# A change to a kernel

A Trainium2 kernel in Tile. Each change is traced through the code before it is run; then its result is given, and at the end why.

## The inputs

From the reference program:

~~~python
D_MODEL = 1024
BATCH = 1
SEQ = 256
DEPTH = 1
ATTN_HEADS = 8
HEAD_DIM = D_MODEL // 16
ATTN_WIDTH = ATTN_HEADS * HEAD_DIM
ROPE_DIM = HEAD_DIM // 4
ROPE_THETA = 500000.0
MOBA_BLOCK = 256
MOBA_TOP_K = 3
QUERY_CHUNK = 64
POOL_WINDOWS = (2, 4, 8, 16)
POOL_GROUPS = len(POOL_WINDOWS)
POOL_WIDTH = D_MODEL // 2
POOL_GROUP_DIM = POOL_WIDTH // POOL_GROUPS
N_BRANCHES = 2
IN_WIDTH = 3 * ATTN_WIDTH + POOL_WIDTH + N_BRANCHES * D_MODEL
D_FF = 2816
CONV_WIDTH = 3
EPS = 1e-6
NEG_INF = -1e30
kernel_name = "hybrid_moba_pool_convffn"
_drawn_inputs = setup_inputs
def setup_inputs(seed: int = 0) -> dict:
    key = jax.random.key(seed)
    ks = jax.random.split(key, 17)
    L = DEPTH
    f32 = jnp.float32
    def nrm(k, shape, scale):
        return jax.random.normal(k, shape, f32) * scale
    return {
        "x": nrm(ks[0], (BATCH, SEQ, D_MODEL), 1.0),
        "norm_mix_g": 1.0 + nrm(ks[1], (L, D_MODEL), 0.02),
        "w_in": nrm(ks[2], (L, D_MODEL, IN_WIDTH), D_MODEL ** -0.5),
        "b_gate": nrm(ks[3], (L, N_BRANCHES * D_MODEL), 0.1),
        "q_norm_g": 1.0 + nrm(ks[4], (L, HEAD_DIM), 0.02),
        "k_norm_g": 1.0 + nrm(ks[5], (L, HEAD_DIM), 0.02),
        "w_pool": nrm(ks[6], (L, POOL_GROUPS, POOL_GROUP_DIM, POOL_GROUP_DIM), POOL_GROUP_DIM ** -0.5),
        "pool_scale": 1.0 + nrm(ks[7], (L, POOL_WIDTH), 0.1),
        "w_branch_attn": nrm(ks[8], (L, ATTN_WIDTH, D_MODEL), ATTN_WIDTH ** -0.5),
        "w_branch_pool": nrm(ks[9], (L, POOL_WIDTH, D_MODEL), POOL_WIDTH ** -0.5),
        "w_out": nrm(ks[10], (L, D_MODEL, D_MODEL), D_MODEL ** -0.5),
        "norm_ffn_g": 1.0 + nrm(ks[11], (L, D_MODEL), 0.02),
        "w_up": nrm(ks[12], (L, D_MODEL, 2 * D_FF), D_MODEL ** -0.5),
        "conv_w": nrm(ks[13], (L, CONV_WIDTH, 2 * D_FF), CONV_WIDTH ** -0.5),
        "conv_b": nrm(ks[14], (L, 2 * D_FF), 0.02),
        "w_down": nrm(ks[15], (L, D_FF, D_MODEL), D_FF ** -0.5),
    }
def setup_inputs(seed=0):
    import zlib
    import numpy as np
    out = dict(_drawn_inputs(seed))
    spreads = {}
    factors = {'norm_mix_g': 4.839,
     'b_gate': 3.091,
     'q_norm_g': 8.0,
     'k_norm_g': 8.0,
     'norm_ffn_g': 4.003,
     'conv_b': 4.211}
    for name, (base, spread) in spreads.items():
        noise = np.random.default_rng([zlib.crc32(name.encode()), seed]).standard_normal(out[name].shape)
        drawn = base * np.exp(spread * noise) if base else spread * noise
        out[name] = __import__('jax').numpy.asarray(drawn.astype(out[name].dtype))
    for name, factor in factors.items():
        out[name] = (out[name] * factor).astype(out[name].dtype)
    return out
~~~

## The kernel

This version passes the check below. Lines that stand in the diff are not repeated here, as marked.

~~~python
from contextlib import ExitStack
import concourse.bass as bass
import concourse.tile as tile
from concourse import mybir
from concourse.masks import make_identity
from concourse._compat import with_exitstack
F32 = mybir.dt.float32
F32R = mybir.dt.float32r
AF = mybir.ActivationFunctionType
ALU = mybir.AluOpType
AX = mybir.AxisListType
P = 128
S = 256
NT = S // P
D = 1024
KD = D // P
H = 8
DH = 64
AW = H * DH
KA = AW // P
PW = 512
NG = 4
WINDOWS = (2, 4, 8, 16)
FF = 2816
KF = FF // P
ROPE = 16
HALF = ROPE // 2
EPS = 1e-6
NEG = -1e30
CH = 2048
C_FFN = 0
C_BG = C_FFN + KD
C_PS = C_BG + 2 * KD
C_CW = C_PS + NG
C_CB = C_CW + 3 * 2 * KF
C_QG = C_CB + 2 * KF
C_KG = C_QG + DH
C_COS = C_KG + DH
# ... lines 39 to 44 stand in the diff
    nc = tc.nc
    const = ctx.enter_context(tc.tile_pool(name="const", bufs=1))
    raw_p = ctx.enter_context(tc.tile_pool(name="raw", bufs=4))
    whi_p = ctx.enter_context(tc.tile_pool(name="whi", bufs=4))
    wlo_p = ctx.enter_context(tc.tile_pool(name="wlo", bufs=4))
# ... lines 50 to 93 stand in the diff
    nc.gpsimd.memset(mask, 0.0)
    nc.gpsimd.affine_select(out=mask[:, 1:3, :], in_=mask[:, 1:3, :], compare_op=ALU.is_ge, fill=NEG,
                            base=0, pattern=[[0, 2], [-1, P]], channel_multiplier=1)
# ... lines 97 to 155 stand in the diff
        q2 = tmp.tile([P, H, DH], F32, tag="q2", bufs=1, name=f"q2_{name}{t}")
        nc.scalar.activation(q2, p3, AF.Square, scale=r)
        nc.vector.scalar_tensor_tensor(qg, p3, r, g, ALU.mult, ALU.mult)
        ss = tmp.tile([P, H], F32, tag="ss", name=f"ss_{name}{t}")
        nc.vector.tensor_reduce(ss, q2, axis=AX.X, op=ALU.add)
# ... lines 161 to 177 stand in the diff
        flat = qg.rearrange("p h d -> p (h d)")
# ... lines 179 to 196 stand in the diff
        for k in range(KD):
            sl = slice(k * 256 + c * P, k * 256 + (c + 1) * P)
            mm3(ps[:, 0:S], (hi[:, sl], lo[:, sl]), (xhi[:, k, :], xlo[:, k, :]), k == 0, k == KD - 1)
        return ps
    poolh = act.tile([P, NG, S], F32R, tag="poolh", name="poolh")
    pooll = act.tile([P, NG, S], F32R, tag="pooll", name="pooll")
    PAD = 16
    def pool_group(g, ps):
        w = WINDOWS[g]
        u = tmp.tile([P, PAD + S], F32, tag="pu", name=f"pu{g}")
        nc.gpsimd.memset(u[:, 0:PAD], 0.0)
        nc.vector.tensor_tensor(u[:, PAD:], ps[:, 0:S], R1, ALU.mult)
        cur, step = u, 1
        while step < w:
            nxt = tmp.tile([P, PAD + S], F32, tag=f"pw{step % 3}", bufs=2, name=f"pw{g}_{step}")
# ... lines 212 to 240 stand in the diff
            rows = slice(j * DH, (j + 1) * DH)
            nc.tensor.matmul(ps[:, j, 0:S], qT[rows, hp, P:S], kT[rows, hp, :], start=True, stop=True)
            nc.tensor.matmul(ps[:, j, S:S + P], qT[rows, hp, 0:P], kT[rows, hp, 0:P], start=True, stop=True)
        sm = tmp.tile([P, 2, 3 * P], F32, tag="sm", name=f"sm{hp}")
        nc.vector.tensor_tensor(sm, ps[:, :, 0:3 * P],
                                mask.rearrange("p a b -> p (a b)")[:, None, :].to_broadcast([P, 2, 3 * P]), ALU.add)
        mx = tmp.tile([P, 2, 2], F32, tag="mx", name=f"mx{hp}")
        nc.vector.tensor_reduce(mx[:, 1, :], sm[:, :, 0:S], axis=AX.X, op=ALU.max)
        nc.vector.tensor_reduce(mx[:, 0, :], sm[:, :, S:3 * P], axis=AX.X, op=ALU.max)
        nc.vector.tensor_scalar(mx, mx, -(DH ** -0.5), None, op0=ALU.mult)
# ... lines 251 to 269 stand in the diff
            h = 2 * hp + j
            cs = slice(h * DH, (h + 1) * DH)
            nc.tensor.matmul(pov[:, 0, j, :], pT[:, j, S:3 * P], vn[:, 0, cs], start=True, stop=True)
            nc.tensor.matmul(pov[:, 1, j, :], pT[:, j, 0:P], vn[:, 0, cs], start=True, stop=False)
# ... lines 274 to 309 stand in the diff
        for k in range(4):
# ... lines 311 to 406 stand in the diff
def _layout(np, x, norm_mix_g, w_in, b_gate, q_norm_g, k_norm_g, w_pool, pool_scale, w_branch_attn,
            w_branch_pool, w_out, norm_ffn_g, w_up, conv_w, conv_b, w_down):
    def cols(v):
        return v.reshape(-1, P).T
    def every(v):
        return np.broadcast_to(v.reshape(1, -1), (P, v.size))
    w_in = w_in[0]
    wqkv = _tiles(np, w_in[:, :3 * AW], 512).reshape(3, P, 2, CH).transpose(0, 2, 1, 3).reshape(6, P, CH)
    wpg = _tiles(np, w_in[:, 3 * AW:], 256).reshape(-1, P, CH)
    up = w_up[0].reshape(D, 2, KF, P).transpose(0, 2, 1, 3).reshape(D, 2 * FF)
    f = np.float32
    inv = np.power(f(500000.0), -(np.arange(HALF, dtype=f) / f(HALF))).astype(f)
    ang = np.arange(S, dtype=f)[:, None] * inv[None, :]
    cos, sin = np.cos(ang).astype(f), np.sin(ang).astype(f)
    cc = np.concatenate([cos, cos], 1).reshape(NT, P, ROPE).transpose(1, 0, 2).reshape(P, -1)
    ss = np.concatenate([-sin, sin], 1).reshape(NT, P, ROPE).transpose(1, 0, 2).reshape(P, -1)
    par = np.concatenate([cols(norm_ffn_g[0]), cols(b_gate[0]), cols(pool_scale[0]),
                          cols(conv_w[0]), cols(conv_b[0]),
                          every(q_norm_g[0]), every(k_norm_g[0]), cc, ss], axis=1)
    return {
        "xT": x[0].T.reshape(KD, P, S).transpose(1, 0, 2),
        "gmix": cols(norm_mix_g[0]),
        "par": par,
        "wqkv": wqkv,
        "wpg": wpg,
        "wpool": w_pool[0].transpose(1, 0, 2).reshape(P, NG * P),
        "wba": _tiles(np, w_branch_attn[0], 512).reshape(2, P, CH),
        "wbp": _tiles(np, w_branch_pool[0], 512).reshape(2, P, CH),
        "wout": _tiles(np, w_out[0], 256).reshape(4, P, CH),
        "wup": _tiles(np, up, 256).reshape(KF, P, CH),
        "wdn": w_down[0].reshape(KF // 2, 2, P, D).transpose(0, 2, 1, 3).reshape(KF // 2, P, CH),
    }
def kernel(**inputs):
    import numpy as np
    import concourse.bacc as bacc
    from concourse.bass_utils import run_bass_kernel_spmd
    nc = bacc.Bacc("TRN2", target_bir_lowering=False, num_devices=1)
    arrays, args = {}, []
    for name, a in _layout(np, **{k: np.asarray(v) for k, v in inputs.items()}).items():
        a = np.ascontiguousarray(a)
        arrays[f"in_{name}"] = a
        args.append(nc.dram_tensor(f"in_{name}", a.shape, mybir.dt.from_np(a.dtype), kind="ExternalInput").ap())
    args.append(nc.dram_tensor("out_T", (P, KD, S), F32, kind="ExternalOutput").ap())
    with tile.TileContext(nc) as tc:
        hybrid_layer_kernel(tc, *args)
    r = run_bass_kernel_spmd(nc, [arrays], core_ids=[0])
    got = r.results[0]["out_T"]
    return np.ascontiguousarray(got.transpose(2, 1, 0).reshape(1, S, D))
~~~

## The check

Each version is built for the chip and then run in the instruction-level simulator with its race detector on. The run must end, and the outputs must be finite and agree with the reference within bounds. A version can fail by a data race, a semaphore race, a deadlock, NaN or inf, wrong values, a read of memory that it has not written, or a refusal by the build. The simulator fills memory that was never written with NaN and refuses most reads of bytes that still belong to an earlier tile. Tile gives a tile its slot at its first write; tiles of one tag take their slots in the order in which the code first writes them, while other ready work may be reordered; a deadlock over slots is found when the kernel is built. The race detector takes semaphore waits and drains, with what follows from them, as order. Queue order serves between TensorE's matmuls and transposes, except in the row-tile case below; on another engine it does not order a compute instruction's write after an earlier compute instruction's read, whatever the distance. It also counts as data races, when nothing orders them, two engines on one PSUM bank and 32-partition quadrant, reads included; two matmuls from different row tiles of one tiling mode into one bank and quadrant; and two Pool instructions in which different Q7 cores both read or both write the same 16 partitions, the cores being counted from each operand's start partition. A wait on an engine's compute instruction covers its earlier compute instructions. Most reads of SBUF or PSUM bytes last written under another tensor's name are refused, padding included.

## Change 1, to the kernel above

~~~diff
--- before.py
+++ after.py
@@ -39,6 +39,7 @@
 C_SIN = C_COS + NT * ROPE
 C_END = C_SIN + NT * ROPE
 LAG = 3
+WARM = 12
 @with_exitstack
 def hybrid_layer_kernel(ctx: ExitStack, tc: tile.TileContext, xT_d, gmix_d, par_d, wqkv_d, wpg_d,
                         wpool_d, wba_d, wbp_d, wout_d, wup_d, wdn_d, out_d):
@@ -50,44 +51,100 @@
     act = ctx.enter_context(tc.tile_pool(name="act", bufs=1))
     mm = ctx.enter_context(tc.tile_pool(name="mm", bufs=4, space=bass.MemoryType.PSUM))
     ps2 = ctx.enter_context(tc.tile_pool(name="ps2", bufs=2, space=bass.MemoryType.PSUM))
+    mixer = ExitStack()
+    tmp = mixer.enter_context(tc.tile_pool(name="tmp", bufs=2))
     def bank(name):
         return mm.tile([P, 512], F32, tag="mm", name=name)
-    def split(hi, lo, src, scale=None):
+    def high(hi, src, scale=1.0):
+        nc.scalar.activation(hi, src, AF.Copy, scale=scale)
+    def low(lo, hi, src, scale=None):
         if scale is None:
-            nc.scalar.activation(hi, src, AF.Copy)
             nc.vector.tensor_tensor(lo, src, hi.bitcast(F32), ALU.subtract)
         else:
-            nc.scalar.activation(hi, src, AF.Copy, scale=scale)
             nc.vector.scalar_tensor_tensor(lo, src, scale, hi.bitcast(F32), ALU.mult, ALU.subtract)
-    def weights(src, name, parts=1, shape=None, n=CH):
-        raw = raw_p.tile([P, CH], F32, tag="raw", name=f"raw_{name}")
-        hi = whi_p.tile([P, CH], F32R, tag="whi", name=f"hi_{name}")
-        lo = wlo_p.tile([P, CH], F32R, tag="wlo", name=f"lo_{name}")
-        step = n // parts
-        for i in range(parts):
-            sl = slice(i * step, (i + 1) * step)
-            nc.sync.dma_start(out=raw[:, sl], in_=src[:, sl])
-        for i in range(parts):
-            sl = slice(i * step, (i + 1) * step)
-            split(hi[:, sl], lo[:, sl], raw[:, sl])
-        return hi, lo
     def mm3(out, st, mv, start, stop, **kw):
         (sh, sl), (mh, ml) = st, mv
         nc.tensor.matmul(out, sh, mh, start=start, stop=False, **kw)
         nc.tensor.matmul(out, sh, ml, start=False, stop=False, **kw)
         nc.tensor.matmul(out, sl, mh, start=False, stop=stop, **kw)
-    mixer = ExitStack()
-    tmp = mixer.enter_context(tc.tile_pool(name="tmp", bufs=2))
+    order = [("q", wqkv_d[c]) for c in range(2)] + [("k", wqkv_d[2 + c]) for c in range(2)]
+    order += [("v", wqkv_d[4 + c]) for c in range(2)] + [("p", wpg_d[c]) for c in range(2)]
+    order += [("g", wpg_d[2 + c]) for c in range(KD)] + [("pool", wpool_d)]
+    order += [("bp", wbp_d[c]) for c in range(2)] + [("ba", wba_d[c]) for c in range(2)]
+    order += [("o", wout_d[c]) for c in range(4)]
+    for i in range(KF):
+        order.append(("up", wup_d[i]))
+        if i >= LAG and (i - LAG) % 2 == 0:
+            order.append(("dn", wdn_d[(i - LAG) // 2]))
+    order += [("dn", wdn_d[c]) for c in range((KF - LAG + 1) // 2, KF // 2)]
+    raws, his, los = {}, {}, {}
+    loaded = [0]
+    def load(parts=1, between=None):
+        c = loaded[0]
+        if c == len(order):
+            return
+        loaded[0] += 1
+        name, src = order[c]
+        n = src.shape[-1]
+        raws[c] = raw_p.tile([P, CH], F32, tag="raw", name=f"raw_{name}{c}")
+        cuts = [i * n // parts for i in range(parts + 1)] if isinstance(parts, int) else parts
+        for i in range(len(cuts) - 1):
+            if between:
+                between(i)
+            nc.sync.dma_start(out=raws[c][:, cuts[i]:cuts[i + 1]], in_=src[:, cuts[i]:cuts[i + 1]])
+    pieces = []
+    for c, (name, src) in enumerate(order):
+        n, parts = src.shape[-1], 4 if name == "q" else 2 if src.shape[-1] == CH else 1
+        pieces += [(c, slice(i * n // parts, (i + 1) * n // parts), i == 0, i == parts - 1) for i in range(parts)]
+    at = [0, 0]
+    def next_high():
+        if at[0] < len(pieces):
+            c, sl, first, _ = pieces[at[0]]
+            at[0] += 1
+            if first:
+                his[c] = whi_p.tile([P, CH], F32R, tag="whi", name=f"hi_{order[c][0]}{c}")
+                los[c] = wlo_p.tile([P, CH], F32R, tag="wlo", name=f"lo_{order[c][0]}{c}")
+            high(his[c][:, sl], raws[c][:, sl])
+    def next_low():
+        if at[1] < at[0]:
+            c, sl, _, last = pieces[at[1]]
+            at[1] += 1
+            low(los[c][:, sl], his[c][:, sl], raws[c][:, sl])
+            if last:
+                load()
+    def ahead():
+        next_high()
+        next_low()
+    used = [0]
+    def chunk(name):
+        c = used[0]
+        used[0] += 1
+        assert order[c][0] == name and all(p[0] > c for p in pieces[at[1]:]), (name, order[c][0])
+        return his[c], los[c]
+    ones = const.tile([P, P], F32, name="ones")
+    nc.vector.memset(ones, 1.0)
     gmix = const.tile([P, KD], F32, name="gmix")
     nc.scalar.dma_start(out=gmix, in_=gmix_d)
     xT = act.tile([P, KD, S], F32, name="xT")
     xhi = act.tile([P, KD, S], F32R, tag="xhi", name="xhi")
     xlo = act.tile([P, KD, S], F32R, tag="xlo", name="xlo")
     par = const.tile([P, C_END], F32, name="par")
+    scrap = const.tile([P, 1], F32, name="scrap")
+    nc.scalar.activation(scrap, ones[:, 0:1], AF.Copy)
+    XC = ([0, 512, 1024, 2048], [0, 1024, 2048])
+    for c in range(2):
+        def with_x(i):
+            sl = slice(4 * c + XC[c][i] // 512, 4 * c + XC[c][i + 1] // 512)
+            nc.sync.dma_start(out=xT[:, sl, :], in_=xT_d[:, sl, :])
+        load(XC[c], with_x)
+    nc.scalar.dma_start(out=par, in_=par_d)
+    load(2)
+    load()
+    warm = bank("ps_warm")
+    for i in range(WARM):
+        nc.tensor.matmul(warm[:, 0:P], ones, ones, start=True, stop=True)
     ident = const.tile([P, P], F32, name="ident")
     make_identity(nc, ident)
-    ones = const.tile([P, P], F32, name="ones")
-    nc.gpsimd.memset(ones, 1.0)
     mhalf = const.tile([P, H], F32, name="mhalf")
     nc.gpsimd.memset(mhalf, -0.5)
     mask = const.tile([P, 3, P], F32, name="mask")
@@ -97,59 +154,50 @@
     rcnt = const.tile([P, 16], F32, name="rcnt")
     nc.gpsimd.iota(rcnt, pattern=[[1, 16]], base=1, channel_multiplier=0,
                    allow_small_or_imprecise_dtypes=True)
+    ssum = tmp.tile([P, S], F32, tag="ssum", bufs=1, name="ssum")
+    for k in range(KD):
+        high(xhi[:, k, :], xT[:, k, :], gmix[:, k:k + 1])
+        low(xlo[:, k, :], xhi[:, k, :], xT[:, k, :], gmix[:, k:k + 1])
+        ahead()
+        if k == 0:
+            nc.gpsimd.tensor_tensor(ssum, xT[:, 0, :], xT[:, 0, :], ALU.mult)
+        else:
+            s1 = tmp.tile([P, S], F32, tag="pl", name=f"s1_{k}")
+            nc.gpsimd.tensor_tensor(s1, xT[:, k, :], xT[:, k, :], ALU.mult)
+            nc.gpsimd.tensor_tensor(ssum, ssum, s1, ALU.add)
     nc.vector.reciprocal(rcnt, rcnt)
-    raws = []
-    for c in range(2):
-        raw = raw_p.tile([P, CH], F32, tag="raw", name=f"raw_q{c}")
-        raws.append(raw)
-        for h in range(2):
-            k = 4 * c + 2 * h
-            nc.sync.dma_start(out=xT[:, k:k + 2, :], in_=xT_d[:, k:k + 2, :])
-            nc.sync.dma_start(out=raw[:, h * 1024:(h + 1) * 1024], in_=wqkv_d[c, :, h * 1024:(h + 1) * 1024])
-    nc.scalar.dma_start(out=par, in_=par_d)
-    wq = []
-    for c in range(2):
-        hi = whi_p.tile([P, CH], F32R, tag="whi", name=f"hi_q{c}")
-        lo = wlo_p.tile([P, CH], F32R, tag="wlo", name=f"lo_q{c}")
-        for h in range(4):
-            k = 4 * c + h
-            split(xhi[:, k, :], xlo[:, k, :], xT[:, k, :], gmix[:, k:k + 1])
-            sl = slice(h * 512, (h + 1) * 512)
-            split(hi[:, sl], lo[:, sl], raws[c][:, sl])
-        wq.append((hi, lo))
-    sq = act.tile([P, 2 * KD, S], F32, tag="gates", name="sq")
-    nc.scalar.activation(sq[:, 0:KD], xT, AF.Square)
-    for n in (4, 2, 1):
-        nc.gpsimd.tensor_tensor(sq[:, 0:n], sq[:, 0:n], sq[:, n:2 * n], ALU.add)
     R1 = const.tile([P, S], F32, name="R1")
-    rtok = const.tile([P, NT], F32, name="rtok")
-    def statistics(ss, rtok, R, name):
-        pr = bank(f"ps_{name}")
+    rtok1 = const.tile([P, NT], F32, name="rtok1")
+    R2 = const.tile([P, S], F32, name="R2")
+    rtok2 = const.tile([P, NT], F32, name="rtok2")
+    diag = const.tile([P, NT, P], F32, name="diag")
+    def token_rms(pr, ss, rtok, name):
         for t in range(NT):
             nc.tensor.matmul(pr[:, t:t + 1], ss[:, t * P:(t + 1) * P], ones[:, 0:1], start=True, stop=True)
         v = const.tile([P, NT], F32, name=f"var_{name}")
         nc.vector.tensor_scalar(v, pr[:, 0:NT], 1.0 / D, EPS, op0=ALU.mult, op1=ALU.add)
         nc.gpsimd.tensor_tensor(rtok, v, mhalf[:, 0:NT], ALU.pow)
-        diag = const.tile([P, NT, P], F32, name=f"diag_{name}")
         for t in range(NT):
             nc.vector.tensor_scalar(diag[:, t, :], ident, rtok[:, t:t + 1], None, op0=ALU.mult)
-        pb = bank(f"ps_{name}b")
-        nc.tensor.matmul(pb[:, 0:S], ones, diag.rearrange("p t c -> p (t c)"), start=True, stop=True)
-        nc.vector.tensor_copy(R, pb[:, 0:S])
+    def spread_rms(pb, R):
+        nc.tensor.matmul(pb, ones, diag.rearrange("p t c -> p (t c)"), start=True, stop=True)
+        nc.vector.tensor_copy(R, pb)
     qkT = act.tile([P, 2, KA, S], F32, tag="qk", name="qkT")
     qT, kT = qkT[:, 0], qkT[:, 1]
     vn = act.tile([P, 2 * NT, AW], F32, tag="v", name="vn")
-    def project(w, name):
+    def project(name, hook):
         pt = [bank(f"ps_{name}{t}") for t in range(NT)]
         for k in range(KD):
-            hi, lo = w[k // 4]
+            if k % 4 == 0:
+                hi, lo = chunk(name)
             sl = slice((k % 4) * 512, (k % 4 + 1) * 512)
             for t in range(NT):
                 ts = slice(t * P, (t + 1) * P)
                 mm3(pt[t], (xhi[:, k, ts], xlo[:, k, ts]), (hi[:, sl], lo[:, sl]), k == 0, k == KD - 1)
+            hook(k)
         return pt
-    def norm_rope(pt, t, gcol, dst, name):
-        r = rtok[:, t:t + 1]
+    def norm_evacuate(pt, t, gcol, name):
+        r = rtok1[:, t:t + 1]
         g = par[:, None, gcol:gcol + DH].to_broadcast([P, H, DH])
         p3 = pt.rearrange("p (h d) -> p h d", d=DH)
         qg = tmp.tile([P, H, DH], F32, tag="qg", name=f"qg_{name}{t}")
@@ -161,17 +209,17 @@
         nc.vector.tensor_scalar(ss, ss, 1.0 / DH, EPS, op0=ALU.mult, op1=ALU.add)
         rh = tmp.tile([P, H], F32, tag="rh", name=f"rh_{name}{t}")
         nc.gpsimd.tensor_tensor(rh, ss, mhalf[:, 0:H], ALU.pow)
-        nc.vector.tensor_tensor(qg, qg, rh[:, :, None].to_broadcast([P, H, DH]), ALU.mult)
+        nc.gpsimd.tensor_tensor(qg, qg, rh[:, :, None].to_broadcast([P, H, DH]), ALU.mult)
         cos = par[:, None, C_COS + t * ROPE:C_COS + (t + 1) * ROPE].to_broadcast([P, H, ROPE])
         sin = par[:, None, C_SIN + t * ROPE:C_SIN + (t + 1) * ROPE]
         ta = tmp.tile([P, H, ROPE], F32, tag="ropea", name=f"ra_{name}{t}")
         tb = tmp.tile([P, H, ROPE], F32, tag="ropeb", name=f"rb_{name}{t}")
-        nc.vector.tensor_tensor(ta, qg[:, :, 0:ROPE], cos, ALU.mult)
-        nc.vector.tensor_tensor(tb[:, :, 0:HALF], qg[:, :, HALF:ROPE],
+        nc.gpsimd.tensor_tensor(ta, qg[:, :, 0:ROPE], cos, ALU.mult)
+        nc.gpsimd.tensor_tensor(tb[:, :, 0:HALF], qg[:, :, HALF:ROPE],
                                 sin[:, :, 0:HALF].to_broadcast([P, H, HALF]), ALU.mult)
-        nc.vector.tensor_tensor(tb[:, :, HALF:ROPE], qg[:, :, 0:HALF],
+        nc.gpsimd.tensor_tensor(tb[:, :, HALF:ROPE], qg[:, :, 0:HALF],
                                 sin[:, :, HALF:ROPE].to_broadcast([P, H, HALF]), ALU.mult)
-        nc.vector.tensor_tensor(qg[:, :, 0:ROPE], ta, tb, ALU.add)
+        nc.gpsimd.tensor_tensor(qg[:, :, 0:ROPE], ta, tb, ALU.add)
         return qg
     def to_heads(qg, t, dst, name):
         pq = bank(f"ps_t{name}{t}")
@@ -179,18 +227,45 @@
         for j in range(KA):
             nc.tensor.transpose(pq[:, j * P:(j + 1) * P], flat[:, j * P:(j + 1) * P], ident)
         nc.scalar.activation(dst[:, :, t * P:(t + 1) * P], pq.rearrange("p (j c) -> p j c", c=P), AF.Copy)
-    ptq = project(wq, "q")
-    statistics(sq[:, 0], rtok, R1, "n1")
-    wk = [weights(wqkv_d[2 + c], f"k{c}", parts=2) for c in range(2)]
-    qg = [norm_rope(ptq[t], t, C_QG, qT, "q") for t in range(NT)]
-    ptk = project(wk, "k")
-    wv = [weights(wqkv_d[4 + c], f"v{c}") for c in range(2)]
+    def on_q(k):
+        if k in (1, 3):
+            next_high()
+            if k == 3:
+                next_low()
+        elif k % 2 == 1:
+            ahead()
+    def on_k(k):
+        if k == 0:
+            stat.append(ps2.tile([P, 2, 512], F32, tag="ps2", name="ps_n1"))
+            token_rms(stat[0][:, 0, :], ssum, rtok1, "n1")
+            for t in range(NT):
+                qg.append(norm_evacuate(ptq[t], t, C_QG, "q"))
+        if k % 2 == 1:
+            ahead()
+        if k == 5:
+            spread_rms(stat[0][:, 1, 0:S], R1)
+    def on_v(k):
+        if k % 2 == 1:
+            ahead()
+        if k == 1:
+            for t in range(NT):
+                kg.append(norm_evacuate(ptk[t], t, C_KG, "k"))
+    qg, kg, stat = [], [], []
+    ptq = project("q", on_q)
+    ptk = project("k", on_k)
+    ptv = project("v", on_v)
+    for t in range(NT):
+        nc.scalar.activation(vn[:, t, :], ptv[t], AF.Copy, scale=rtok1[:, t:t + 1])
     for t in range(NT):
         to_heads(qg[t], t, qT, "q")
-    kg = [norm_rope(ptk[t], t, C_KG, kT, "k") for t in range(NT)]
-    ptv = project(wv, "v")
-    for t in range(NT):
-        nc.scalar.activation(vn[:, t, :], ptv[t], AF.Copy, scale=rtok[:, t:t + 1])
+    due = {}
+    clock = [0]
+    def later(n, fn, *args):
+        due.setdefault(clock[0] + n, []).append((fn, args))
+    def tick():
+        clock[0] += 1
+        for fn, args in due.pop(clock[0], []):
+            fn(*args)
     def feature_tile(w, c, name):
         hi, lo = w
         ps = bank(f"ps_{name}")
@@ -212,29 +287,29 @@
             nc.gpsimd.tensor_copy(nxt[:, 0:step], cur[:, 0:step])
             nc.gpsimd.tensor_tensor(nxt[:, step:], cur[:, step:], cur[:, 0:PAD + S - step], ALU.add)
             cur, step = nxt, 2 * step
+        later(2, pool_mean, g, u, cur)
+    def pool_mean(g, u, cur):
+        w = WINDOWS[g]
         pl = tmp.tile([P, S], F32, tag="pl", name=f"pl{g}")
         nc.vector.scalar_tensor_tensor(pl, cur[:, PAD:], 1.0 / w, u[:, PAD:], ALU.mult, ALU.subtract)
         fix = tmp.tile([P, 16], F32, tag="fix", name=f"fix{g}")
         nc.vector.tensor_tensor(fix[:, 0:w - 1], cur[:, PAD:PAD + w - 1], rcnt[:, 0:w - 1], ALU.mult)
         nc.vector.tensor_tensor(pl[:, 0:w - 1], fix[:, 0:w - 1], u[:, PAD:PAD + w - 1], ALU.subtract)
-        split(poolh[:, g, :], pooll[:, g, :], pl)
+        high(poolh[:, g, :], pl)
+        later(1, low, pooll[:, g, :], poolh[:, g, :], pl)
     for b in range(2):
-        w = weights(wpg_d[b], f"p{b}")
+        w = chunk("p")
         for c in range(2):
-            pool_group(2 * b + c, feature_tile(w, c, f"u{b}{c}"))
+            ps = feature_tile(w, c, f"u{b}{c}")
+            tick()
+            ahead()
+            pool_group(2 * b + c, ps)
         if b == 0:
             for t in range(NT):
                 to_heads(kg[t], t, kT, "k")
-    gates = act.tile([P, 2 * KD, S], F32, tag="gates", name="gates")
-    def gate_block(b):
-        w = weights(wpg_d[2 + b], f"g{b}")
-        for c in range(2):
-            f = 2 * b + c
-            ps = feature_tile(w, c, f"g{b}{c}")
-            nc.vector.tensor_tensor(gates[:, f, :], ps[:, 0:S], R1, ALU.mult)
     ath = act.tile([P, KA, S], F32R, tag="ath", name="ath")
     atl = act.tile([P, KA, S], F32R, tag="atl", name="atl")
-    last_exp = []
+    gates = act.tile([P, 2 * KD, S], F32, name="gates")
     def scores(hp):
         ps = ps2.tile([P, 2, 512], F32, tag="ps2", name=f"ps_s{hp}")
         for j in range(2):
@@ -251,19 +326,20 @@
         sums = tmp.tile([P, 2, 2], F32, tag="sums", name=f"sums{hp}")
         for j in range(2):
             for t, cols in ((1, slice(0, S)), (0, slice(S, 3 * P))):
-                e = nc.scalar.activation(sm[:, j, cols], sm[:, j, cols], AF.Exp, bias=mx[:, t, j:j + 1],
-                                         scale=DH ** -0.5, accum_out=sums[:, t, j:j + 1])
-        last_exp.append(e)
-        rs = tmp.tile([P, 2, 2], F32, tag="rs", name=f"rs{hp}")
-        nc.vector.reciprocal(rs, sums)
-        return sm, rs
-    def values(hp, sm, rs):
+                nc.scalar.activation(sm[:, j, cols], sm[:, j, cols], AF.Exp, bias=mx[:, t, j:j + 1],
+                                     scale=DH ** -0.5, accum_out=sums[:, t, j:j + 1])
+        later(2, weigh, hp, sm, sums)
+    def weigh(hp, sm, sums):
         pp = ps2.tile([P, 2, 512], F32, tag="ps2", name=f"ps_p{hp}")
         for j in range(2):
             for b in range(3):
                 nc.tensor.transpose(pp[:, j, b * P:(b + 1) * P], sm[:, j, b * P:(b + 1) * P], ident)
+        rs = tmp.tile([P, 2, 2], F32, tag="rs", name=f"rs{hp}")
+        nc.vector.reciprocal(rs, sums)
         pT = tmp.tile([P, 2, 3 * P], F32, tag="pT", name=f"pT{hp}")
         nc.scalar.activation(pT, pp[:, :, 0:3 * P], AF.Copy)
+        later(1, values, hp, pT, rs)
+    def values(hp, pT, rs):
         po = bank(f"ps_o{hp}")
         pov = po[:, 0:2 * P].rearrange("p (t j d) -> p t j d", t=2, j=2)
         for j in range(2):
@@ -274,36 +350,41 @@
             nc.tensor.matmul(pov[:, 1, j, :], pT[:, j, P:S], vn[:, 1, cs], start=False, stop=True)
         an = tmp.tile([P, 2, 2, DH], F32, tag="an", name=f"an{hp}")
         nc.vector.tensor_tensor(an, pov, rs[:, :, :, None].to_broadcast([P, 2, 2, DH]), ALU.mult)
-        return an
+        later(1, heads_out, hp, an)
     def heads_out(hp, an):
         pa = bank(f"ps_a{hp}")
         for t in range(NT):
             nc.tensor.transpose(pa[:, t * P:(t + 1) * P], an[:, t].rearrange("p j d -> p (j d)"), ident)
-        split(ath[:, hp, :], atl[:, hp, :], pa[:, 0:S])
-    sc, an = {}, {}
-    for step in range(KA + 2):
-        if step < KA:
-            sc[step] = scores(step)
-        gate_block(step) if step < KD else None
-        if 1 <= step <= KA:
-            an[step - 1] = values(step - 1, *sc[step - 1])
-        if 2 <= step <= KA + 1:
-            heads_out(step - 2, an[step - 2])
-    for b in range(KA + 2, KD):
-        gate_block(b)
-    with tc.issue_after(last_exp[-1].ins):
-        for f in range(2 * KD):
+        high(ath[:, hp, :], pa[:, 0:S])
+        low(atl[:, hp, :], ath[:, hp, :], pa[:, 0:S])
+    def sigmoids(*fs):
+        for f in fs:
             nc.scalar.activation(gates[:, f, :], gates[:, f, :], AF.Sigmoid, bias=par[:, C_BG + f:C_BG + f + 1])
-    wph, wpl = weights(wpool_d, "wpool", n=NG * P)
+    GORDER = list(range(KD // 2, KD)) + list(range(KD // 2))
+    for n in range(2 * KD):
+        if n % 4 == 0:
+            scores(n // 4)
+        b, c = n // 2, n % 2
+        if c == 0:
+            w = chunk("g")
+        ps = feature_tile(w, c, f"g{n}")
+        tick()
+        ahead()
+        nc.vector.tensor_tensor(gates[:, n, :], ps[:, 0:S], R1, ALU.mult)
+        if n == 2 * KD - 2:
+            sigmoids(*range(KD, n + 1))
+    sigmoids(2 * KD - 1)
+    wph, wpl = chunk("pool")
+    pm = [bank(f"ps_m{i}") for i in range(2)]
     for g in range(NG):
-        ps = bank(f"ps_m{g}")
         sl = slice(g * P, (g + 1) * P)
-        mm3(ps[:, 0:S], (wph[:, sl], wpl[:, sl]), (poolh[:, g, :], pooll[:, g, :]), True, True)
-        split(poolh[:, g, :], pooll[:, g, :], ps[:, 0:S], par[:, C_PS + g:C_PS + g + 1])
-    mixer.close()
-    tmp = ctx.enter_context(tc.tile_pool(name="ffn", bufs=2))
-    mh = act.tile([P, KD, S], F32R, tag="qk", name="mh")
-    ml = act.tile([P, KD, S], F32R, tag="v", name="ml")
+        o = pm[g // 2][:, (g % 2) * S:(g % 2 + 1) * S]
+        mm3(o, (wph[:, sl], wpl[:, sl]), (poolh[:, g, :], pooll[:, g, :]), True, True)
+    for g in range(NG):
+        o = pm[g // 2][:, (g % 2) * S:(g % 2 + 1) * S]
+        high(poolh[:, g, :], o, par[:, C_PS + g:C_PS + g + 1])
+        low(pooll[:, g, :], poolh[:, g, :], o, par[:, C_PS + g:C_PS + g + 1])
+    ahead()
     def branch(src, oph, opl, j, w):
         hi, lo = w
         ps = bank(f"ps_b{src}{j}")
@@ -311,96 +392,161 @@
             sl = slice(k * 512 + (j % 4) * P, k * 512 + (j % 4 + 1) * P)
             mm3(ps[:, 0:S], (hi[:, sl], lo[:, sl]), (oph[:, k, :], opl[:, k, :]), k == 0, k == 3)
         return ps
-    for c in range(2):
-        w = weights(wbp_d[c], f"bp{c}")
-        for j in range(4 * c, 4 * c + 4):
-            ps = branch("p", poolh, pooll, j, w)
-            nc.vector.tensor_tensor(gates[:, KD + j, :], ps[:, 0:S], gates[:, KD + j, :], ALU.mult)
-    for c in range(2):
-        w = weights(wba_d[c], f"ba{c}")
-        for j in range(4 * c, 4 * c + 4):
-            ps = branch("a", ath, atl, j, w)
-            nc.vector.tensor_tensor(gates[:, j, :], ps[:, 0:S], gates[:, j, :], ALU.mult)
-            nc.vector.tensor_tensor(gates[:, j, :], gates[:, j, :], gates[:, KD + j, :], ALU.add)
-            split(mh[:, j, :], ml[:, j, :], gates[:, j, :])
+    for j in range(KD):
+        if j % 4 == 0:
+            w = chunk("bp")
+        ps = branch("p", poolh, pooll, j, w)
+        if j % 2 == 1:
+            tick()
+            ahead()
+        sigmoids(j)
+        nc.vector.tensor_tensor(gates[:, KD + j, :], ps[:, 0:S], gates[:, KD + j, :], ALU.mult)
+    mixer.close()
+    tmp = ctx.enter_context(tc.tile_pool(name="ffn", bufs=2))
+    mh = act.tile([P, KD, S], F32R, tag="qk", name="mh")
+    ml = act.tile([P, KD, S], F32R, tag="v", name="ml")
+    pend = []
+    for j in range(KD):
+        if j % 4 == 0:
+            w = chunk("ba")
+        ps = branch("a", ath, atl, j, w)
+        if j % 2 == 1:
+            ahead()
+        nc.vector.tensor_tensor(gates[:, j, :], ps[:, 0:S], gates[:, j, :], ALU.mult)
+        nc.gpsimd.tensor_tensor(gates[:, j, :], gates[:, j, :], gates[:, KD + j, :], ALU.add)
+        high(mh[:, j, :], gates[:, j, :])
+        if j:
+            low(ml[:, j - 1, :], mh[:, j - 1, :], gates[:, j - 1, :])
+    low(ml[:, KD - 1, :], mh[:, KD - 1, :], gates[:, KD - 1, :])
     hhi = act.tile([P, KD, S], F32R, tag="xhi", name="hhi")
     hlo = act.tile([P, KD, S], F32R, tag="xlo", name="hlo")
     ss2 = tmp.tile([P, S], F32, tag="ss2", bufs=1, name="ss2")
-    def paired(w, opers, name):
+    def tile_part(w, opers, c, ps, ks):
         hi, lo = w
         oph, opl = opers
-        ps = [bank(f"ps_{name}{c}") for c in range(2)]
-        for ks in (range(KD - 1), range(KD - 1, KD)):
+        for k in ks:
+            sl = slice(k * 256 + c * P, k * 256 + (c + 1) * P)
+            mm3(ps[:, 0:S], (hi[:, sl], lo[:, sl]), (oph[:, k, :], opl[:, k, :]), k == 0, k == KD - 1)
+    def residual(j, ps):
+        nc.vector.tensor_tensor(xT[:, j, :], ps[:, 0:S], xT[:, j, :], ALU.add)
+        high(hhi[:, j, :], xT[:, j, :], par[:, C_FFN + j:C_FFN + j + 1])
+        s2 = tmp.tile([P, S], F32, tag="s2", name=f"s2_{j}")
+        nc.scalar.activation(s2, xT[:, j, :], AF.Square)
+        if j == 0:
+            nc.gpsimd.tensor_copy(ss2, s2)
+        else:
+            nc.gpsimd.tensor_tensor(ss2, ss2, s2, ALU.add)
+        low(hlo[:, j, :], hhi[:, j, :], xT[:, j, :], par[:, C_FFN + j:C_FFN + j + 1])
+    for b in range(4):
+        w = chunk("o")
+        ps = [bank(f"ps_out{b}{c}") for c in range(2)]
+        if b == 0:
+            for ks in (range(KD - 1), range(KD - 1, KD)):
+                for c in range(2):
+                    tile_part(w, (mh, ml), c, ps[c], ks)
+            ahead()
+            residual(0, ps[0])
+            ahead()
+            residual(1, ps[1])
+        else:
             for c in range(2):
-                for k in ks:
-                    sl = slice(k * 256 + c * P, k * 256 + (c + 1) * P)
-                    mm3(ps[c][:, 0:S], (hi[:, sl], lo[:, sl]), (oph[:, k, :], opl[:, k, :]),
-                        k == 0, k == KD - 1)
-        return ps
-    for b in range(4):
-        w = weights(wout_d[b], f"o{b}")
-        ps = paired(w, (mh, ml), f"o{b}")
-        for c in range(2):
-            j = 2 * b + c
-            nc.vector.tensor_tensor(xT[:, j, :], ps[c][:, 0:S], xT[:, j, :], ALU.add)
-            split(hhi[:, j, :], hlo[:, j, :], xT[:, j, :], par[:, C_FFN + j:C_FFN + j + 1])
-            s2 = tmp.tile([P, S], F32, tag="s2", name=f"s2_{j}")
-            nc.scalar.activation(s2, xT[:, j, :], AF.Square)
-            if j == 0:
-                nc.gpsimd.tensor_copy(ss2, s2)
-            else:
-                nc.gpsimd.tensor_tensor(ss2, ss2, s2, ALU.add)
-    R2 = const.tile([P, S], F32, name="R2")
-    rtok2 = const.tile([P, NT], F32, name="rtok2")
-    acc = [ps2.tile([P, 2, 512], F32, tag="ps2", name=f"ps_d{i}") for i in range(2)]
+                tile_part(w, (mh, ml), c, ps[c], range(KD))
+                ahead()
+                residual(2 * b + c, ps[c])
     acch, accl = {}, {}
-    def conv(ps, f, name):
+    def taps(u, f, c):
+        cw = [par[:, C_CW + j * 2 * KF + f:C_CW + j * 2 * KF + f + 1] for j in range(3)]
+        nc.vector.scalar_tensor_tensor(c[:, 1:S], u[:, 0:S - 1], cw[1], c[:, 1:S], ALU.mult, ALU.add)
+        nc.vector.scalar_tensor_tensor(c[:, 2:S], u[:, 0:S - 2], cw[0], c[:, 2:S], ALU.mult, ALU.add)
+    def normed(ps, f, name):
         u = tmp.tile([P, S], F32, tag="u", bufs=3, name=f"u_{name}")
         nc.vector.tensor_tensor(u, ps[:, 0:S], R2, ALU.mult)
-        cw = [par[:, C_CW + j * 2 * KF + f:C_CW + j * 2 * KF + f + 1] for j in range(3)]
-        cb = par[:, C_CB + f:C_CB + f + 1]
         c = tmp.tile([P, S], F32, tag="cv", bufs=4, name=f"c_{name}")
-        nc.scalar.activation(c, u, AF.Identity, scale=cw[2], bias=cb)
-        nc.vector.scalar_tensor_tensor(c[:, 1:S], u[:, 0:S - 1], cw[1], c[:, 1:S], ALU.mult, ALU.add)
-        nc.vector.scalar_tensor_tensor(c[:, 2:S], u[:, 0:S - 2], cw[0], c[:, 2:S], ALU.mult, ALU.add)
-        return c
-    def up(i):
-        w = weights(wup_d[i], f"up{i}")
-        ps = paired(w, (hhi, hlo), f"up{i}")
-        if i == 0:
-            statistics(ss2, rtok2, R2, "n2")
-        cg = conv(ps[0], i, f"g{i}")
-        cv = conv(ps[1], KF + i, f"v{i}")
-        nc.scalar.activation(cg, cg, AF.Silu)
-        nc.vector.tensor_tensor(cv, cg, cv, ALU.mult)
-        ah = tmp.tile([P, S], F32R, tag="ah", bufs=LAG + 2, name=f"ah{i}")
-        al = tmp.tile([P, S], F32R, tag="al", bufs=LAG + 2, name=f"al{i}")
-        split(ah, al, cv)
-        acch[i], accl[i] = ah, al
+        cw = par[:, C_CW + 2 * 2 * KF + f:C_CW + 2 * 2 * KF + f + 1]
+        nc.scalar.activation(c, u, AF.Identity, scale=cw, bias=par[:, C_CB + f:C_CB + f + 1])
+        return u, c
+    def gate_part(i, ps):
+        return normed(ps, i, f"g{i}")
+    def gate_done(i, uc):
+        taps(uc[0], i, uc[1])
+        nc.scalar.activation(uc[1], uc[1], AF.Silu)
+    def value_done(i, g, uc):
+        taps(uc[0], KF + i, uc[1])
+        nc.vector.tensor_tensor(uc[1], g[1], uc[1], ALU.mult)
+        acch[i] = tmp.tile([P, S], F32R, tag="ah", bufs=LAG + 2, name=f"ah{i}")
+        accl[i] = tmp.tile([P, S], F32R, tag="al", bufs=LAG + 2, name=f"al{i}")
+        high(acch[i], uc[1])
+        return uc[1]
+    acc = []
     wd = {}
-    def down(i):
-        if i % 2 == 0:
-            wd[i // 2] = weights(wdn_d[i // 2], f"dn{i // 2}")
+    def down(i, ms):
+        if i % 2 == 0 and i // 2 not in wd:
+            wd[i // 2] = chunk("dn")
         hi, lo = wd[i // 2]
-        for m in range(KD):
+        for m in ms:
             sl = slice((i % 2) * D + m * P, (i % 2) * D + (m + 1) * P)
-            (sh, s_l), (a, b) = (hi[:, sl], lo[:, sl]), (acch[i], accl[i])
             o = acc[m // 4][:, (m // 2) % 2, (m % 2) * S:(m % 2 + 1) * S]
             first = i == 0 and m % 2 == 0
-            last = i == KF - 1
-            nc.tensor.matmul(o, sh, a, start=first, stop=False, skip_group_check=True)
-            nc.tensor.matmul(o, sh, b, start=False, stop=False, skip_group_check=True)
-            nc.tensor.matmul(o, s_l, a, start=False, stop=last, skip_group_check=True)
-    for i in range(KF + LAG):
-        if i < KF:
-            up(i)
+            nc.tensor.matmul(o, hi[:, sl], acch[i], start=first, stop=False, skip_group_check=True)
+            nc.tensor.matmul(o, hi[:, sl], accl[i], start=False, stop=False, skip_group_check=True)
+            nc.tensor.matmul(o, lo[:, sl], acch[i], start=False, stop=i == KF - 1, skip_group_check=True)
+    def finish(i, act_i):
+        low(accl[i], acch[i], act_i)
+    w0 = chunk("up")
+    ps0 = [bank(f"ps_up0{c}") for c in range(2)]
+    for ks in (range(KD - 1), range(KD - 1, KD)):
+        for c in range(2):
+            tile_part(w0, (hhi, hlo), c, ps0[c], ks)
+    ahead()
+    ahead()
+    stat = ps2.tile([P, 2, 512], F32, tag="ps2", name="ps_n2")
+    token_rms(stat[:, 0, :], ss2, rtok2, "n2")
+    w1 = chunk("up")
+    ps1 = [bank(f"ps_up1{c}") for c in range(2)]
+    tile_part(w1, (hhi, hlo), 0, ps1[0], range(KD))
+    spread_rms(stat[:, 1, 0:S], R2)
+    ug = gate_part(0, ps0[0])
+    uv = normed(ps0[1], KF, "v0")
+    gate_done(0, ug)
+    done = value_done(0, ug, uv)
+    ahead()
+    for i in range(1, KF):
+        if i > 1:
+            w1 = chunk("up")
+            ps1 = [bank(f"ps_up{i}{c}") for c in range(2)]
+            tile_part(w1, (hhi, hlo), 0, ps1[0], range(KD))
+            ahead()
+        finish(i - 1, done)
+        ug = gate_part(i, ps1[0])
+        tile_part(w1, (hhi, hlo), 1, ps1[1], range(KD))
+        ahead()
+        gate_done(i, ug)
+        uv = normed(ps1[1], KF + i, f"v{i}")
         if i >= LAG:
-            down(i - LAG)
+            if i == LAG:
+                acc += [ps2.tile([P, 2, 512], F32, tag="ps2", name=f"ps_d{n}") for n in range(2)]
+            down(i - LAG, range(KD))
+            ahead()
+        done = value_done(i, ug, uv)
+    finish(KF - 1, done)
+    for i in range(KF - LAG, KF - 2):
+        down(i, range(KD))
+        ahead()
+        ahead()
     for b in range(4):
+        for i in (KF - 2, KF - 1):
+            down(i, (2 * b, 2 * b + 1))
         o = tmp.tile([P, 2, S], F32, tag="o", bufs=2, name=f"o{b}")
         nc.vector.tensor_tensor(o, acc[b // 2][:, b % 2, :].rearrange("p (a s) -> p a s", a=2),
                                 xT[:, 2 * b:2 * b + 2, :], ALU.add)
         nc.sync.dma_start(out=out_d[:, 2 * b:2 * b + 2, :], in_=o)
+    last = {}
+    for i in nc.cur_bb.bb.instructions:
+        if i.engine in last:
+            tc.add_manual_dep(i, last[i.engine].name,
+                              mybir.DependencyInfo(mybir.DependencyClass.NoSync, mybir.DependencyReason.DATA),
+                              reason="program order")
+        last[i.engine] = i
 def _tiles(np, w, cols):
     k, n = w.shape
     return w.reshape(k // P, P, n // cols, cols).transpose(2, 1, 0, 3)
~~~

### Trace

1. Hunks in order.
 - The constant `WARM` is added.
 - `tmp` (bufs=2) opens earlier. `split` becomes `high` (ACT) and `low` (DVE). `weights` becomes `order`, `load`, `pieces`, `ahead`, `chunk` over the tags raw, whi and wlo (4 slots each).
 - `ones` moves to DVE; `scrap`, a warm-up bank and new x loads appear.
 - The x loop sums squares on Pool into `ssum`. `statistics` becomes `token_rms` and `spread_rms` on a `ps2` tile.
 - `norm_rope` becomes `norm_evacuate`, with rope on Pool. `project` takes hooks `on_q`, `on_k`, `on_v`, and the `to_heads` calls for q move behind the v projection.
 - `later`/`tick` defer pool means, weigh, values and heads.
 - Gate, branch, output and FFN loops are reordered. `acc` is taken at i=3.
 - A final loop adds a NoSync edge between successive instructions of each engine, reason "program order".

2. Does `chunk`'s assertion hold? Pieces: q 0-7, k 8-11, v 12-15, p 16-19, g 20-35, pool 36, bp 37-40, ba 41-44, o 45-52, then two for each of 33 up/dn chunks, 119 in all.
 - The x loop leaves `at`=[8,8]. `on_q` gives three lows and four highs: [12,11]. The first k chunk needs 10 lows. The second needs 12 and has 13.
 - After k the state is [16,15], after v [20,19], after p [24,23], after g [40,39].
 - bp starts at 40 (needs 39), ba at 44 (needs 43), o at 48 (needs 47), up0 at 56 (needs 55).
 - At i=3, up needs 61 and has 62; dn0 needs 63 and has 64. Each two later trips consume six pieces and issue six. The last, dn10, needs 119 and has 119.
 The assertions hold.

3. Weight slots under program order. Chunk c takes a slot when its first high is traced. c4 comes in `on_k(1)`, after q0's last matmul. c16 comes at gate n=12, with c12 last used at n=9. c33 comes at i=5, with dn0 (c29) last used by `down(1)` at i=4. Each slot's earlier readers precede it in the text, and `load` comes after the raw tile's last low. No cycle arises here.

4. Deferred work. Pool group g runs at clock g+1, its mean at g+3 and its low at g+4. So two `pu` and two `pl` tiles are live, which matches bufs=2. The last `scores` is traced at clock 16; weigh, values and heads follow at 18, 19 and 20, and n=15 ticks to 20. Everything is emitted before branch "a" reads `ath`.

5. Accumulation bits. In `pm`, the start of the second half comes after the first half's group has closed. The Trainium skill's page on PSUM says that `first_mm` clears bits and not data, so the finished half survives. In `down`, the even m starts each bank; the odd m finds clear bits and overwrites. Sums are sound.

6. The mm banks through q, k, v. Four slots exist.
 - `warm` has one; its last access is a matmul, so it frees.
 - ptq0 and ptq1 take two. ptk0 and ptk1 take the remaining two at k=0 of the k projection.
 - `on_k(0)` evacuates ptq0 and ptq1, so ptv0 and ptv1 can take those.
 From then on the four banks are ptk0, ptk1, ptv0, ptv1, and the next tile of the tag is `ps_tq0` in `to_heads`.

7. The qg tag. `qg = tmp.tile([P, H, DH], F32, tag="qg", ...)` has no bufs argument, so it has two slots from `tmp`. `on_k(0)` fills both with qg_q0 and qg_q1. Their last readers are the PE transposes in `to_heads(qg[t], t, qT, "q")`, now traced after `project("v", on_v)`. `on_v(1)` calls `norm_evacuate(ptk[t], t, C_KG, "k")`, which writes qg_k0. Can qg_k0 obtain a slot? Only once the q0 transposes have run.

8. Can PE reach the q0 transposes while DVE is held at the qg_k0 write? The v projection must end first. It needs pieces 12-15. Lows through index 14 come in `on_k`, and index 15 comes from the `ahead()` in `on_v(1)`, which precedes the `norm_evacuate` calls. So all v matmuls can run, and this part alone does not block.

9. Next the transpose needs a bank for `ps_tq0`. Candidates:
 - ptk0: read by the DVE `scalar_tensor_tensor(qg, p3, ...)`, the very instruction that waits.
 - ptk1: its DVE reader is later on the same engine.
 - ptv0, ptv1: released by `nc.scalar.activation(vn[:, t, :], ptv[t], ...)` on ACT, behind both k evacuations in program order.

10. Does ACT get there? `on_v(1)` gives ACT `q2_k0` and then `q2_k1`. The tag is `"q2", bufs=1`. q2_k0 can be written, since q2_q1 has been reduced. q2_k1 needs q2_k0 released, whose reader is `nc.vector.tensor_reduce(ss, q2, ...)`. That DVE line follows the `scalar_tensor_tensor` writing qg_k0. ACT therefore stops at the Square for k1, before the vn copies.

11. Could reordering escape? The reduce of q2_k0 is ready by data, and the vn copies are ready once v is projected. Free reordering might let either pass. The closing loop chains every instruction to the preceding one of its engine, `tc.add_manual_dep(i, last[i.engine].name, ...)`, so neither DVE nor ACT may skip. The cycle is closed: the DVE write of qg_k0 waits for the PE transpose of qg_q0; that waits for an mm bank; that waits for the ACT copy of ptv0; that waits for the ACT Square into q2_k1; that waits for the DVE reduce of q2_k0; that comes after the DVE write of qg_k0.

12. Remaining places, briefly. `ps2` tiles: ps_n1 is released by the R1 copy, and each scores/weigh pair uses two. `acc` is taken after ps_n2's readers. The Pool rope operands are in SBUF, as the skill's rule that GpSimd cannot touch PSUM demands. `R1` is written in `on_k(5)` before its readers.

13. Weighing. The arithmetic, chunk counts and bit handling trace clean. The cycle over qg (2 slots), q2 (1 slot) and mm (4 banks) depends on no timing, because the added edges fix each engine's order. It should be met while slots are assigned at build time, before any value is computed. The forecast is a deadlock over slots.

Verdict before the run: it deadlocks (chance of passing: 7 in 100).

### Result

The version deadlocked.

~~~text
DeadlockException: Deadlock detected!
Tile q2_k1_413 (needed by I-414, InstActivation from kernel.py::205) is waiting for a slot of tag 'q2' of pool 'tmp' (bufs=1); all of that tag's slots are held by q2_k0_397.
Tile qg_k0_396 (needed by I-399, InstTensorScalarPtr from kernel.py::206) is waiting for a slot of tag 'qg' of pool 'tmp' (bufs=2); all of that tag's slots are held by qg_q0_284, qg_q1_300.
Tile raw_g10_458 (needed by I-459, InstDMACopy from kernel.py::94) is waiting for a slot of tag 'raw' of pool 'raw' (bufs=4); all of that tag's slots are held by raw_g8_358, raw_g9_394, raw_p6_252, raw_p7_326.
Tile ps_tq0_476 (needed by I-477, InstMatmult from kernel.py::228) is waiting for a slot of tag 'mm' of pool 'mm' (bufs=4); all of that tag's slots are held by ps_k0_268, ps_k1_269, ps_v0_376, ps_v1_377.
If the tiles on a line above must be live at the same time, raise bufs= for their tag or give some of them another tag.
  line 596, in kernel: with tile.TileContext(nc) as tc:
~~~

## Trying a fix

Steps 7 to 11 found it: qg_k0 waits on qg_q0 and qg_q1 (bufs=2), ps_tq0 on ps_k0, ps_k1, ps_v0 and ps_v1 (bufs=4), q2_k1 on q2_k0 (bufs=1). The raw_g10 line follows from the stall. The k evacuations must come after the q transposes.

~~~diff
--- before.py
+++ after.py
@@ -248,7 +248,4 @@
         if k % 2 == 1:
             ahead()
-        if k == 1:
-            for t in range(NT):
-                kg.append(norm_evacuate(ptk[t], t, C_KG, "k"))
     qg, kg, stat = [], [], []
     ptq = project("q", on_q)
@@ -259,4 +256,6 @@
     for t in range(NT):
         to_heads(qg[t], t, qT, "q")
+    for t in range(NT):
+        kg.append(norm_evacuate(ptk[t], t, C_KG, "k"))
     due = {}
     clock = [0]
~~~

The vn copies now precede both k Squares on ACT, so ps_v0 and ps_v1 free banks for the q transposes, which free both qg slots before DVE writes qg_k0. ps_k0 and ps_k1 stay live longer, but the first pool projections can take the banks of ps_tq0 and ps_tq1. No space is added, where two more qg slots would cost 4 KiB per partition. The risk is a second fault in the later phases that the build never reached. Chance of passing: 80 in 100.

The patched version passed the check.

The run confirms that moving the k evacuations behind the q transposes ends the deadlock; the patched version was not run on a chip. The patch cures the fault and gives up the overlap of those evacuations with the v projection. "must come after" is too strong: four `qg` slots would break the cycle too, space permitting. Nor need both slots be free "before DVE writes qg_k0": one suffices, and the other serves qg_k1.

## Why change 1 failed

The rule comes from the message and the code: a write waits while all slots of its tag are held, and with each engine pinned to program order, it waits for ever when the release of every one of those slots stands behind the waiting write or waits for work behind it. Before the change, `to_heads(qg[t], t, qT, "q")` stood ahead of the k `norm_rope` calls and ahead of `ptv = project(wv, "v")`, so the q tiles were read before k needed their slots and before v took banks. No closing `tc.add_manual_dep(...)` loop held the engines to the text either.

On a chip. The build stops while the instructions are being ordered, so no program exists and nothing reaches a chip.

The trace in hindsight. The cause was reached as well as the outcome, and steps 7 to 11 decided it. Step 11 says that free reordering "might let either pass"; that is a possibility, not run. The trace did not foresee the raw_g10 line. The patched version keeps the q transposes behind the v projection, two qg slots, the one q2 slot and the ordering loop, and moves the k evacuations alone. Its pass shows that the position of those calls was enough to close the cycle or open it, and that no later phase held a second fault that the check reports.

To carry over. When a change moves a tile's last reader behind another phase, or pins each engine to program order, count the live tiles of every tag at that point and follow each slot's release through the engines' queues, looking for a release that is queued behind the waiting write or needs its result.
